# A change to a kernel

A Trainium2 kernel in Tile for eight cores. Each change is traced through the code before it is run; then its result is given, and at the end why.

## The inputs

From the reference program:

~~~python
D_MODEL = 1024
BATCH = 1
SEQ = 512
DEPTH = 1
DEC_BATCH = 1
DEC_SEQ = 1024
PAST_LEN = 128
CONV_W = D_MODEL // 2
POOL_W = D_MODEL // 2
N_POOL_GROUPS = 4
POOL_GC = POOL_W // N_POOL_GROUPS
POOL_WINDOWS = (2, 4, 8, 16)
KERNEL_SIZE = 31
IN_COLS = 2 * CONV_W + POOL_W
N_EXPERTS = 16
CAPACITY_FACTOR = 2
D_EXPERT = 2 * D_MODEL
PLE_DIM = 256
EPS = 1e-6
kernel_name = "hybrid_conv_pool_ec_encoder"
_drawn_inputs = setup_float32
def setup_float32(seed: int = 0) -> dict:
    key = jax.random.key(0)
    ks = jax.random.split(key, 24)
    f = jnp.float32
    nrm = lambda k, shape, scale: jax.random.normal(k, shape, f) * scale
    return {
        "x_prompt": nrm(ks[0], (BATCH, SEQ, D_MODEL), 1.0),
        "x_sample": nrm(ks[1], (DEC_BATCH, DEC_SEQ, D_MODEL), 1.0),
        "p_prompt": nrm(ks[2], (DEPTH, BATCH, SEQ, PLE_DIM), 1.0),
        "p_sample": nrm(ks[3], (DEPTH, DEC_BATCH, DEC_SEQ, PLE_DIM), 1.0),
        "norm1_g": 1.0 + nrm(ks[4], (DEPTH, D_MODEL), 0.02),
        "w_in": nrm(ks[5], (DEPTH, D_MODEL, IN_COLS), D_MODEL ** -0.5),
        "conv_k": nrm(ks[6], (DEPTH, KERNEL_SIZE, 1, CONV_W), KERNEL_SIZE ** -0.5),
        "conv_b": nrm(ks[7], (DEPTH, CONV_W), 0.02),
        "conv_ln_g": 1.0 + nrm(ks[8], (DEPTH, CONV_W), 0.02),
        "conv_ln_b": nrm(ks[9], (DEPTH, CONV_W), 0.02),
        "pool_w": nrm(ks[10], (DEPTH, N_POOL_GROUPS, POOL_GC, POOL_GC), POOL_GC ** -0.5),
        "pool_scale": 1.0 + nrm(ks[11], (DEPTH, N_POOL_GROUPS, POOL_GC), 0.1),
        "w_out": nrm(ks[12], (DEPTH, D_MODEL, D_MODEL), D_MODEL ** -0.5),
        "norm2_g": 1.0 + nrm(ks[13], (DEPTH, D_MODEL), 0.02),
        "w_router": nrm(ks[14], (DEPTH, D_MODEL, N_EXPERTS), D_MODEL ** -0.5),
        "w_gate": nrm(ks[15], (DEPTH, N_EXPERTS, D_MODEL, D_EXPERT), D_MODEL ** -0.5),
        "w_up": nrm(ks[16], (DEPTH, N_EXPERTS, D_MODEL, D_EXPERT), D_MODEL ** -0.5),
        "w_down": nrm(ks[17], (DEPTH, N_EXPERTS, D_EXPERT, D_MODEL), D_EXPERT ** -0.5),
        "w_ple": nrm(ks[18], (DEPTH, PLE_DIM, D_MODEL), PLE_DIM ** -0.5),
        "w_pg": nrm(ks[19], (DEPTH, D_MODEL, D_MODEL), D_MODEL ** -0.5),
        "b_pg": nrm(ks[20], (DEPTH, D_MODEL), 0.02),
        "final_g": 1.0 + nrm(ks[21], (D_MODEL,), 0.02),
    }
def setup_float32(seed=0):
    import zlib
    import numpy as np
    out = dict(_drawn_inputs(seed))
    spreads = {}
    factors = {'norm1_g': 3.583,
     'conv_b': 3.83,
     'conv_ln_g': 5.438,
     'conv_ln_b': 6.709,
     'norm2_g': 4.704,
     'b_pg': 200.0,
     'final_g': 20.769}
    for name, (base, spread) in spreads.items():
        noise = np.random.default_rng([zlib.crc32(name.encode()), seed]).standard_normal(out[name].shape)
        drawn = base * np.exp(spread * noise) if base else spread * noise
        out[name] = __import__('jax').numpy.asarray(drawn.astype(out[name].dtype))
    for name, factor in factors.items():
        out[name] = (out[name] * factor).astype(out[name].dtype)
    return out
def setup_inputs():
    return {k: jnp.asarray(v).astype(jnp.bfloat16) for k, v in setup_float32(0).items()}
~~~

## The kernel

This version passes the check below.

~~~python
import numpy as np
import concourse.bass as bass
import concourse.tile as tile
from concourse import mybir
F32, BF16, F16 = mybir.dt.float32, mybir.dt.bfloat16, mybir.dt.float16
ACT = mybir.ActivationFunctionType
ALU = mybir.AluOpType
AX = mybir.AxisListType
GROUP = [list(range(8))]
EPS = 1e-6
RING = 13
def input_shard_spec():
    c8 = ("core_a", "core_b", "hbm")
    return {
        "p_prompt": (None, None, c8, None),
        "p_sample": (None, None, c8, None),
        "w_gate": (None, c8, None, None),
        "w_up": (None, c8, None, None),
        "w_down": (None, c8, None, None),
    }
def _tables():
    a = np.arange(128)
    ct = np.zeros((128, 784), np.float32)
    ct[:, 0:128] = np.eye(128)
    ct[:, 128:256] = a[None, :]
    ct[:, 256:384] = a[:, None] >= a[None, :]
    for q in range(4):
        ct[:, 384 + q * 64:384 + (q + 1) * 64] = (16 * q + a[:, None] % 16) == np.arange(64)[None, :]
    ct[:, 768:770] = a[:, None] % 2 == np.arange(2)[None, :]
    ct[:, 640:768] = ct[:, 256:384].reshape(128, 2, 4, 16).transpose(0, 2, 1, 3).reshape(128, 128)
    mask = np.ones((8, 128), np.float32)
    mask[0, 0:32] = 0
    mask[7, 96:128] = 0
    icnt = np.zeros((8, 4, 192), np.float32)
    for r in range(8):
        for g, w in enumerate((2, 4, 8, 16)):
            for base, n, L in ((0, 64, 512), (64, 128, 1024)):
                t = np.arange(n) + r * n
                lo = np.maximum(t - w // 2, 0)
                hi = np.minimum(t + w // 2 - 1, L - 1)
                icnt[r, g, base:base + n] = 1.0 / (hi - lo + 1)
    return ct, mask.reshape(8, 128, 1), icnt.reshape(8, 768)
def run(g):
    for _ in g:
        pass
def adv(g, n):
    for _ in range(n):
        next(g, None)
def mix(main, side, every, first=0):
    n = -first
    for _ in main:
        n += 1
        if n >= every:
            n = 0
            next(side, None)
        yield
    run(side)
class Seq:
    def __init__(self, name, n):
        self.s, self.n, self.nx, self.L, self.cap = name, n, n + 32, 8 * n, n
        self.nt = self.L // 128
def kernel(tc, ins, outs):
    nc = tc.nc
    ve, sc, gp, pe = nc.vector, nc.scalar, nc.gpsimd, nc.tensor
    ct_np, mask_np, icnt_np = _tables()
    ct_d = nc.inline_tensor(ct_np, name="ctab")
    mask_d = nc.inline_tensor(mask_np, name="masktab")
    icnt_d = nc.inline_tensor(icnt_np, name="icnttab")
    P, S = Seq("P", 64), Seq("S", 128)
    from contextlib import ExitStack
    es = ExitStack()
    cp = es.enter_context(tc.sbuf_pool(name="cp", bufs=1))
    wp = es.enter_context(tc.sbuf_pool(name="wp", bufs=RING))
    lp = es.enter_context(tc.sbuf_pool(name="lp", bufs=1))
    psm = es.enter_context(tc.psum_pool(name="psm", bufs=4))
    pst = es.enter_context(tc.psum_pool(name="pst", bufs=2))
    pss = es.enter_context(tc.psum_pool(name="pss", bufs=2))
    fs = ExitStack()
    fp = fs.enter_context(tc.sbuf_pool(name="fp", bufs=1))
    def mm_tile(shape, dtype=F32, name="mm"):
        return psm.tile(shape, dtype, name=name, tag="mm")
    def tr_tile(shape, dtype=F32, name="tr"):
        return pst.tile(shape, dtype, name=name, tag="tr")
    def sm_tile(shape, dtype=F32, name="sm"):
        return pss.tile(shape, dtype, name=name, tag="sm")
    def wtile(dtype=BF16):
        return wp.tile([128, 8192 // mybir.dt.size(dtype)], dtype, name="w", tag="w")
    pid = nc.sync.partition_id()
    pida = nc.scalar.partition_id()
    xs, xp = ins["x_sample"], ins["x_prompt"]
    xB = fp.tile([128, 1024], BF16, name="xB")
    xA = fp.tile([128, 1024], BF16, name="xA")
    prv, nxt = (pid + 7) & 7, (pid + 1) & 7
    prva = (pida + 7) & 7
    nc.sync.dma_start(out=xB[32:96, :], in_=xp[0, bass.ds(pid * 64, 64), :])
    nc.scalar.dma_start(out=xB[16:32, :], in_=xp[0, bass.ds(prva * 64 + 48, 16), :])
    nc.sync.dma_start(out=xB[96:112, :], in_=xp[0, bass.ds(nxt * 64, 16), :])
    nc.scalar.dma_start(out=xB[0:16, :], in_=xs[0, bass.ds(prva * 128 + 112, 16), :])
    nc.sync.dma_start(out=xB[112:128, :], in_=xs[0, bass.ds(nxt * 128, 16), :])
    kck = fp.tile([31, 512], BF16, name="kck", tag="kck")
    nc.gpsimd.dma_start(out=kck[:], in_=ins["conv_k"][0, :, 0, :])
    g1b = fp.tile([128, 1024], BF16, name="g1b", tag="g1b")
    nc.gpsimd.dma_start(out=g1b[:], in_=ins["norm1_g"][0:1, :].to_broadcast([128, 1024]))
    mask = cp.tile([128, 1], F32, name="mask")
    ct = cp.tile([128, 784], F32, name="ct")
    nc.sync.dma_start(out=ct[:, 0:128], in_=ct_d[:, 0:128])
    hTu = wtile(F16)
    nc.scalar.dma_start(out=mask[:], in_=mask_d[bass.ds(pida, 1), :, :].rearrange("a p f -> (a p) f"))
    nc.scalar.dma_start(out=xA[:], in_=xs[0, bass.ds(pida * 128, 128), :])
    def load_w(src, pat_k):
        t = wtile()
        v = t[:].rearrange("p (k f) -> p k f", k=pat_k)
        nc.sync.dma_start(out=v, in_=src.rearrange("(k p) f -> p k f", p=128))
        return v
    w_in = {}
    for j in (2, 0, 1):
        w_in[j] = load_w(ins["w_in"][0, :, j * 512:(j + 1) * 512], 8)
    nc.sync.dma_start(out=ct[:, 128:784], in_=ct_d[:, 128:784])
    vin = fp.tile([24, 128], BF16, name="vin")
    nc.sync.dma_start(out=vin[0:4, :], in_=ins["conv_b"][0].rearrange("(a b) -> a b", b=128))
    nc.sync.dma_start(out=vin[4:8, :], in_=ins["conv_ln_g"][0].rearrange("(a b) -> a b", b=128))
    nc.sync.dma_start(out=vin[8:12, :], in_=ins["conv_ln_b"][0].rearrange("(a b) -> a b", b=128))
    nc.sync.dma_start(out=vin[12:16, :], in_=ins["pool_scale"][0])
    nc.sync.dma_start(out=vin[16:24, :], in_=ins["norm2_g"][0].rearrange("(a b) -> a b", b=128))
    icnt = fp.tile([128, 4, 192], F32, name="icnt")
    nc.sync.dma_start(out=icnt[:].rearrange("p a b -> p (a b)"), in_=icnt_d[bass.ds(pid, 1), :].to_broadcast([128, 768]))
    poolw = fp.tile([128, 4, 128], BF16, name="poolw")
    nc.sync.dma_start(out=poolw[:], in_=ins["pool_w"][0].rearrange("g c d -> c g d"))
    wr = fp.tile([128, 8, 16], BF16, name="wr")
    nc.sync.dma_start(out=wr[:], in_=ins["w_router"][0].rearrange("(k p) e -> p k e", p=128))
    w_out = [load_w(ins["w_out"][0, :, j * 512:(j + 1) * 512], 8) for j in range(2)]
    ones = cp.tile([128, 1], BF16, name="ones")
    ve.memset(ones[:], 1.0)
    mones = cp.tile([128, 1], BF16, name="mones")
    ve.memset(mones[:], -1.0)
    onerow = cp.tile([1, 128], BF16, name="onerow")
    ve.memset(onerow[:], 1.0)
    mhalf = cp.tile([128, 1], F32, name="mhalf")
    ve.memset(mhalf[:], -0.5)
    epst = cp.tile([128, 1], F32, name="epst")
    ve.memset(epst[:], EPS)
    warm = cp.tile([128, 1], F32, name="warm")
    idf = ct[:, 0:128]
    idb = cp.tile([128, 128], BF16, name="idb")
    idh = cp.tile([128, 128], F16, name="idh")
    gem = ct[:, 256:384]
    def rstd_of(src, scale, eps, n, name):
        t = lp.tile([128, 1], F32, name=name + "t")
        ve.tensor_scalar(out=t[0:n], in0=src, scalar1=scale, scalar2=eps, op0=ALU.mult, op1=ALU.add)
        r = lp.tile([128, 1], F32, name=name + "r")
        gp.tensor_tensor(out=r[0:n], in0=t[0:n], in1=mhalf[0:n], op=ALU.pow)
        return r
    for q in (P, S):
        o = 0 if q is P else 1536
        q.hT = [hTu[:, o + i * 8 * q.nx:o + (i + 1) * 8 * q.nx].rearrange("p (k t) -> p k t", k=8) for i in range(2)]
    def norm1_stat(tn, x):
        ss = lp.tile([128, 1], F32, name="ss" + tn)
        junk = fp.tile([128, 1024], BF16, name="junk", tag="t2k" if tn == "A" else "h2kb")
        sc.activation(out=junk[:], in_=x[:], func=ACT.Square, accum_out=ss[:])
        sq = lp.tile([128, 1], F32, name="sq" + tn)
        sc.activation(out=sq[:], in_=ss[:], func=ACT.Sqrt, scale=1.0 / 1024, bias=epst[:])
        return sq
    def norm1_rstd(tn, sq):
        r = lp.tile([128, 1], F32, name="r1" + tn)
        ve.reciprocal(out=r[:], in_=sq[:])
        if tn == "B":
            rm = lp.tile([128, 1], F32, name="rm")
            ve.tensor_tensor(out=rm[:], in0=r[:], in1=mask[:], op=ALU.mult)
            r = rm
        return r
    def norm1(tn, x, r):
        h = fp.tile([128, 1024], F32, name="h", tag="f4k")
        hh = fp.tile([128, 1024], F16, name="hh", tag="h2ka")
        hl = fp.tile([128, 1024], F16, name="hl", tag="h2kb")
        for c in (slice(0, 512), slice(512, 1024)):
            ve.scalar_tensor_tensor(out=h[:, c], in0=x[:, c], scalar=r[:], in1=g1b[:, c], op0=ALU.mult, op1=ALU.mult)
            sc.copy(out=hh[:, c], in_=h[:, c])
        for c in (slice(0, 512), slice(512, 1024)):
            ve.tensor_tensor(out=hl[:, c], in0=h[:, c], in1=hh[:, c], op=ALU.subtract)
        yield
        for i, src in enumerate((hh, hl)):
            for k0 in (0, 4):
                tp = tr_tile([128, 4, 128], F16)
                for k in range(4):
                    pe.transpose(tp[:, k, :], src[:, (k0 + k) * 128:(k0 + k + 1) * 128], idh[:])
                if tn == "B":
                    (sc.copy if k0 else ve.tensor_copy)(out=P.hT[i][:, k0:k0 + 4, :], in_=tp[:, :, 16:112])
                    sc.copy(out=S.hT[i][:, k0:k0 + 4, 0:16], in_=tp[:, :, 0:16])
                    ve.tensor_copy(out=S.hT[i][:, k0:k0 + 4, 144:160], in_=tp[:, :, 112:128])
                else:
                    (sc.copy if k0 else ve.tensor_copy)(out=S.hT[i][:, k0:k0 + 4, 16:144], in_=tp[:])
    EN = mybir.EngineType
    es.enter_context(tc.manual_schedule(engines={EN.PE, EN.DVE, EN.Activation}))
    sc.activation(out=warm[:], in_=epst[:], func=ACT.Sqrt)
    ve.tensor_copy(out=idb[:], in_=idf)
    ve.tensor_copy(out=idh[:], in_=idf)
    kps = sm_tile([128, 4, 32], BF16)
    for j in range(4):
        pe.transpose(kps[:, j, 0:31], kck[:, j * 128:(j + 1) * 128], idb[0:31, 0:31])
    kT = fp.tile([128, 4, 31], F32, name="kT")
    ve.tensor_scalar(out=kT[:], in0=kps[:, :, 0:31], scalar1=0.5, scalar2=None, op0=ALU.mult)
    sB = norm1_stat("B", xB)
    nB = norm1("B", xB, norm1_rstd("B", sB))
    sA = norm1_stat("A", xA)
    next(nB)
    run(nB)
    nA = norm1("A", xA, norm1_rstd("A", sA))
    next(nA)
    diag = []
    for j in range(2):
        d = wtile()[:, 0:3968].rearrange("p (k c) -> p k c", k=31)
        gp.affine_select(out=d, in_=kT[:, j, :].unsqueeze(2).to_broadcast([128, 31, 128]), pattern=[[0, 31], [1, 128]],
                         compare_op=ALU.is_equal, fill=0.0, base=0, channel_multiplier=-1)
        diag.append(d)
    def in_matmul(out, q, unit, j):
        m = 0
        for i in range(2):
            for k in range(8):
                pe.matmul(out, lhsT=w_in[unit][:, k, j * 128:(j + 1) * 128], rhs=q.hT[i][:, k, :], start=m == 0, stop=m == 15)
                m += 1
    def zpool(q):
        q.zp = fp.tile([128, 4, q.nx], F32, name="zp" + q.s)
        for g in (3, 2, 1, 0):
            zp = mm_tile([128, q.nx], name="zpp")
            in_matmul(zp[:], q, 2, g)
            sc.copy(out=q.zp[:, g, :], in_=zp[:])
            yield
    def zconv(q):
        n, nx, s = q.n, q.nx, q.s
        q.uh = fp.tile([128, 2, nx], F16, name="uh" + s)
        q.ul = fp.tile([128, 2, nx], F16, name="ul" + s)
        q.u3 = fp.tile([128, 2, nx], F32, name="u3" + s)
        for j in (2, 3, 0, 1):
            zz = mm_tile([128, 2, nx], name="zz")
            in_matmul(zz[:, 0, :], q, 0, j)
            in_matmul(zz[:, 1, :], q, 1, j)
            th = fp.tile([128, 160], F32, name="th", tag="th", bufs=2)
            sc.activation(out=th[:, 0:nx], in_=zz[:, 1, :], func=ACT.Tanh, scale=0.5)
            if j >= 2:
                u2 = q.u3[:, j - 2, :]
            else:
                u2 = fp.tile([128, 160], F32, name="u2", tag="u2", bufs=2)[:, 0:nx]
            ve.scalar_tensor_tensor(out=u2, in0=th[:, 0:nx], scalar=1.0, in1=zz[:, 0, :], op0=ALU.add, op1=ALU.mult)
            if j < 2:
                sc.copy(out=q.uh[:, j, :], in_=u2)
            yield
            if j < 2:
                ve.tensor_tensor(out=q.ul[:, j, :], in0=u2, in1=q.uh[:, j, :], op=ALU.subtract)
            yield
    def conv(q):
        n, s = q.n, q.s
        for j in range(2):
            cps = mm_tile([128, n], name="cps")
            for i, src in enumerate((q.uh, q.ul)):
                for k in range(31):
                    pe.matmul(cps[:], lhsT=diag[j][:, k, :], rhs=src[:, j, 1 + k:1 + k + n], start=(i == 0 and k == 0), stop=(i == 1 and k == 30))
                if i == 0:
                    yield
            sc.activation(out=q.c[:, j, :], in_=cps[:], func=ACT.Identity, bias=cb[:, j:j + 1])
            yield
    def taps(q):
        n = q.n
        q.c = fp.tile([128, 4, n], F32, name="c" + q.s)
        for k in range(31):
            for j in (2, 3):
                c, u = q.c[:, j, :], q.u3[:, j - 2, 1 + k:1 + k + n]
                if k == 0:
                    ve.tensor_scalar(out=c, in0=u, scalar1=kT[:, j, 0:1], scalar2=cb[:, j:j + 1], op0=ALU.mult, op1=ALU.add)
                else:
                    ve.scalar_tensor_tensor(out=c, in0=u, scalar=kT[:, j, k:k + 1], in1=c, op0=ALU.mult, op1=ALU.add)
                yield
    def pool_branch(q):
        n, nx, s = q.n, q.nx, q.s
        q.yh = fp.tile([128, 8, n], F16, name="yh" + s, tag="h2ka" if q is S else "yhP")
        q.yl = fp.tile([128, 8, n], F16, name="yl" + s, tag="h2kb" if q is S else "ylP")
        base = 0 if q is P else 64
        q.phl_ = {}
        for g in (3, 2, 1, 0):
            a = q.zp[:, g, :]
            cur, lo, hi = a, 0, nx
            for st in range(g + 1):
                left = 1 if st == 0 else 1 << (st - 1)
                right = 0 if st == 0 else 1 << (st - 1)
                nxt_t = fp.tile([128, 160], F32, name="pw", tag="pw", bufs=3)
                gp.tensor_tensor(out=nxt_t[:, lo + left:hi - right], in0=cur[:, lo:hi - right - left], in1=cur[:, lo + left + right:hi], op=ALU.add)
                cur, lo, hi = nxt_t, lo + left, hi - right
            m1 = fp.tile([128, 128], F32, name="pm1", tag="pm1", bufs=4)
            gp.tensor_tensor(out=m1[:, 0:n], in0=cur[:, 16:16 + n], in1=icnt[:, g, base:base + n], op=ALU.mult)
            gp.tensor_tensor(out=m1[:, 0:n], in0=m1[:, 0:n], in1=a[:, 16:16 + n], op=ALU.subtract)
            ph = fp.tile([128, 128], F16, name="ph", tag="ph", bufs=4)
            gp.tensor_copy(out=ph[:, 0:n], in_=m1[:, 0:n])
            pl = fp.tile([128, 128], F16, name="pl", tag="pl", bufs=4)
            gp.tensor_tensor(out=pl[:, 0:n], in0=m1[:, 0:n], in1=ph[:, 0:n], op=ALU.subtract)
            q.phl_[g] = (ph, pl)
    def pool_mm(q):
        n = q.n
        for g in (3, 2, 1, 0):
            ph, pl = q.phl_[g]
            yps = mm_tile([128, n], name="yps")
            pe.matmul(yps[:], lhsT=poolw[:, g, :], rhs=ph[:, 0:n], start=True, stop=False)
            pe.matmul(yps[:], lhsT=poolw[:, g, :], rhs=pl[:, 0:n], start=False, stop=True)
            sc.activation(out=q.yh[:, 4 + g, :], in_=yps[:], func=ACT.Copy, scale=psc[:, g:g + 1])
            ve.scalar_tensor_tensor(out=q.yl[:, 4 + g, :], in0=yps[:], scalar=psc[:, g:g + 1], in1=q.yh[:, 4 + g, :], op0=ALU.mult, op1=ALU.subtract)
    def layer_norm(q):
        n, s = q.n, q.s
        lnp = sm_tile([n, 512], F32, name="lnp" + s)
        for j in (0, 1, 2, 3):
            pe.transpose(lnp[:, j * 128:(j + 1) * 128], q.c[:, j, :], idf)
        bst = lp.tile([128, 6], F32, name="bst" + s)
        ve.bn_stats(out=bst[0:n], in_=lnp[:])
        bag = lp.tile([128, 2], F32, name="bag" + s)
        ve.bn_aggr(out=bag[0:n], in_=bst[0:n])
        r = rstd_of(bag[0:n, 1:2], 1.0, EPS, n, "ln" + s)
        yield
        cn = fp.tile([128, 512], F32, name="cn", tag="g1b")
        ve.tensor_scalar(out=cn[0:n], in0=lnp[:], scalar1=bag[0:n, 0:1], scalar2=r[0:n], op0=ALU.subtract, op1=ALU.mult)
        yield
        cnp = tr_tile([128, 4, n], F32, name="cnp")
        nr = fp.tile([128, 4, n], F32, name="nr", tag="nr")
        for j in range(4):
            pe.transpose(cnp[:, j, :], cn[0:n, j * 128:(j + 1) * 128], ct[0:n, 0:n])
        yield
        for j in range(4):
            if j % 2:
                sc.activation(out=nr[:, j, :], in_=cnp[:, j, :], func=ACT.Identity, scale=lg[:, j:j + 1], bias=lb[:, j:j + 1])
            else:
                ve.tensor_scalar(out=nr[:, j, :], in0=cnp[:, j, :], scalar1=lg[:, j:j + 1], scalar2=lb[:, j:j + 1], op0=ALU.mult, op1=ALU.add)
        t = fp.tile([128, 4, n], F32, name="nt", tag="nt")
        sc.activation(out=t[:], in_=nr[:], func=ACT.Tanh, scale=0.5)
        yield
        ve.scalar_tensor_tensor(out=t[:], in0=t[:], scalar=1.0, in1=nr[:], op0=ALU.add, op1=ALU.mult)
        sc.activation(out=q.yh[:, 0:4, :], in_=t[:], func=ACT.Copy, scale=0.5)
        yield
        ve.scalar_tensor_tensor(out=q.yl[:, 0:4, :], in0=t[:], scalar=0.5, in1=q.yh[:, 0:4, :], op0=ALU.mult, op1=ALU.subtract)
    def x1_first(q):
        n, s = q.n, q.s
        xsrc, idsl = (xB, idb[:, 32:96]) if q is P else (xA, idb[:])
        q.xps = [mm_tile([128, 4, n], name="xps") for _ in range(2)]
        for d in range(8):
            xps = q.xps[d // 4][:, d % 4, :]
            pe.matmul(xps, lhsT=xsrc[:, d * 128:(d + 1) * 128], rhs=idsl, start=d % 4 == 0, stop=False, skip_group_check=True)
        for g in (3, 2, 1, 0):
            for d in range(8):
                for src in (q.yh, q.yl):
                    pe.matmul(q.xps[d // 4][:, d % 4, :], lhsT=w_out[d // 4][:, 4 + g, (d % 4) * 128:(d % 4 + 1) * 128], rhs=src[:, 4 + g, :], start=False, stop=False, skip_group_check=True)
            yield
    def x1_router(q):
        n, s = q.n, q.s
        x1T = fp.tile([128, 8, n], F32, name="x1T" + s, tag="f4k" if q is S else "t2k")
        q.x1 = lp.tile([128, 1024], F32, name="x1" + s)
        for dg in range(2):
            for dd in range(4):
                for k in range(4):
                    for src in (q.yh, q.yl):
                        pe.matmul(q.xps[dg][:, dd, :], lhsT=w_out[dg][:, k, dd * 128:(dd + 1) * 128], rhs=src[:, k, :], start=False, stop=k == 3 and src is q.yl, skip_group_check=True)
            (sc.copy if dg else ve.tensor_copy)(out=x1T[:, dg * 4:dg * 4 + 4, :], in_=q.xps[dg][:])
        yield
        lgp = sm_tile([n, 16], F32, name="lgp")
        ss2 = lp.tile([128, 2], F32, name="ss2" + s)
        tps = []
        for dg in range(2):
            tp = tr_tile([n, 512], F32, name="x1p")
            for dd in range(4):
                pe.transpose(tp[:, dd * 128:(dd + 1) * 128], x1T[:, dg * 4 + dd, :], idf)
            for d in range(dg * 4, dg * 4 + 4):
                pe.matmul(lgp[:], lhsT=x1T[:, d, :], rhs=gw[:, d, :], start=d == 0, stop=d == 7)
            junk = fp.tile([128, 512], BF16, name="junk2", tag="kck")
            sc.activation(out=junk[0:n], in_=tp[:], func=ACT.Square, accum_out=ss2[0:n, dg:dg + 1])
            tps.append(tp)
        yield
        mx = lp.tile([128, 1], F32, name="mx" + s)
        ve.reduce_max(out=mx[0:n], in_=lgp[:], axis=AX.X)
        sst = lp.tile([128, 1], F32, name="sst" + s)
        ve.tensor_tensor(out=sst[0:n], in0=ss2[0:n, 0:1], in1=ss2[0:n, 1:2], op=ALU.add)
        r2 = rstd_of(sst[0:n], 1.0 / 1024, EPS, n, "r2" + s)
        yield
        nmx = lp.tile([128, 1], F32, name="nmx" + s)
        ve.scalar_tensor_tensor(out=nmx[0:n], in0=mx[0:n], scalar=-1.0, in1=r2[0:n], op0=ALU.mult, op1=ALU.mult)
        ex = lp.tile([128, 16], F32, name="ex" + s)
        se = lp.tile([128, 1], F32, name="se" + s)
        sc.activation(out=ex[0:n], in_=lgp[:], func=ACT.Exp, scale=r2[0:n], bias=nmx[0:n], accum_out=se[0:n])
        q.n2 = lp.tile([128, 1024], BF16, name="n2" + s, tag="n2" + s)
        for dg in range(2):
            c = slice(dg * 512, (dg + 1) * 512)
            if dg == 1:
                rse = lp.tile([128, 1], F32, name="rse" + s)
                ve.reciprocal(out=rse[0:n], in_=se[0:n])
                pr = lp.tile([128, 16], F32, name="pr" + s)
                ve.tensor_scalar(out=pr[0:n], in0=ex[0:n], scalar1=rse[0:n], scalar2=None, op0=ALU.mult)
                p3 = lp.tile([128, 8, 3, 2], BF16, name="p3" + s)
                prv = pr[0:n].rearrange("t (s e) -> t s e", e=2)
                for c3 in range(3):
                    ve.tensor_copy(out=p3[0:n, :, c3, :], in_=prv)
                    if c3 < 2:
                        ve.tensor_tensor(out=prv, in0=prv, in1=p3[0:n, :, c3, :], op=ALU.subtract)
            ve.tensor_scalar(out=q.n2[0:n, c], in0=tps[dg][:], scalar1=r2[0:n], scalar2=None, op0=ALU.mult)
        for dg in range(2):
            sc.copy(out=q.x1[0:n, dg * 512:(dg + 1) * 512], in_=tps[dg][:])
        yield
        ptp = sm_tile([48, n], BF16, name="ptp")
        pe.transpose(ptp[:], p3[0:n].rearrange("t s c e -> t (s c e)"), idb[0:n, 0:n])
        q.pT = lp.tile([48, 128], BF16, name="pT" + s, tag="pT" + s)
        ve.tensor_copy(out=q.pT[:, 0:n], in_=ptp[:])
    def exchange(q, n2g):
        n, s = q.n, q.s
        q.n2g = n2g
        q.pg = lp.tile([6, 8, n], BF16, name="pg" + s)
        pat = dict(repeat="R p f -> S p R f") if q is S else dict(repeat="R (q p) f -> S (R p) q f", sizes=dict(q=4))
        with tc.collective(replica_groups=GROUP, shared_outs=[q.pg[:], q.n2g[:]], sems=2, stream="x" + s) as cc:
            i0 = cc.remote_dma_broadcast_einops(q.pg[:], q.pT[:, 0:n], remote_sem=cc.sems[0], rearrange="R (S x) t -> S x R t")
            i1 = cc.remote_dma_broadcast_einops(q.n2g[:], q.n2[0:n, :], remote_sem=cc.sems[1], **pat)
            cc.wait_inc(cc.sems[0], i0, acquire=[q.pg[:]])
            cc.wait_inc(cc.sems[1], i1, acquire=[q.n2g[:]])
    def route_prep(q):
        n, s, nt = q.n, q.s, q.nt
        pg = q.pg[:].rearrange("e r t -> e (r t)")
        ptm = sm_tile([128, nt, 2], F32, name="ptm")
        for i in range(nt):
            pe.matmul(ptm[:, i, :], lhsT=pg[:, i * 128:(i + 1) * 128], rhs=selT[:], start=True, stop=True)
        q.pt = lp.tile([128, nt, 2], F32, name="pt" + s)
        ve.tensor_copy(out=q.pt[:], in_=ptm[:])
    def prob_rows(q, e):
        pg = q.pg[:].rearrange("e r t -> e (r t)")
        if q is S or e == 0:
            q.prow = lp.tile([128, 1024], F32, name="prow", tag="prow")
        for h in range(q.L // 512):
            bps = tr_tile([128, 512], F32, name="bps")
            pe.matmul(bps[:], lhsT=sel[:, e, :], rhs=pg[:, h * 512:(h + 1) * 512], start=True, stop=True)
            if q is S:
                sc.copy(out=q.prow[:, h * 512:(h + 1) * 512], in_=bps[:])
            else:
                sc.copy(out=q.prow[:, e * 512:(e + 1) * 512].rearrange("p (q r t) -> p q r t", q=4, t=16), in_=bps[:].rearrange("p (r q t) -> p q r t", q=4, t=16))
    def gate_probs(q):
        nt, s = q.nt, q.s
        src = q.pt
        if q is P:
            pgq = lp.tile([6, 4, 128], BF16, name="pgq", tag="n2P")
            ve.tensor_copy(out=pgq[:].rearrange("e q (r t) -> e q r t", t=16), in_=q.pg[:].rearrange("e r (q t) -> e q r t", t=16))
            ptm = sm_tile([128, nt, 2], F32, name="ptm")
            for i in range(nt):
                pe.matmul(ptm[:, i, :], lhsT=pgq[:, i, :], rhs=selT[:], start=True, stop=True)
            src = lp.tile([128, nt, 2], F32, name="ptg")
            ve.tensor_copy(out=src[:], in_=ptm[:])
        q.phl = lp.tile([128, nt, 2, 2], BF16, name="phl" + s)
        ve.tensor_copy(out=q.phl[:, :, :, 0], in_=src[:])
        ve.tensor_tensor(out=q.phl[:, :, :, 1], in0=src[:], in1=q.phl[:, :, :, 0], op=ALU.subtract)
    def rank_mm(q, e, i, M, E):
        nt = q.nt
        if i == 0:
            q.rps = sm_tile([128, nt], F32, name="rps")
        rps = q.rps
        for k in range(nt):
            pe.matmul(rps[:, k:k + 1], lhsT=M[:, k * 128:(k + 1) * 128], rhs=ones[:], start=(i == 0 and k == 0), stop=i == nt - 1, skip_group_check=True)
        if q is S:
            pe.matmul(rps[:, i:i + 1], lhsT=E[:], rhs=mones[:], start=False, stop=i == nt - 1, skip_group_check=True)
    def rank(q, e):
        s, L, cap, nt = q.s, q.L, q.cap, q.nt
        prow = q.prow[:] if q is S else q.prow[:, e * 512:(e + 1) * 512]
        def part(t, a, b):
            if q is S:
                return t[:, a * 128:b * 128]
            return t.rearrange("p (q c) -> p q c", q=4)[:, :, a * 32:b * 32]
        Ms = []
        def compare(i):
            if q is S or i % 2 == 0:
                q.MM = lp.tile([128, 1024], BF16, name="M", tag="M", bufs=4)
            M = q.MM[:] if q is S else q.MM[:, (i % 2) * 512:(i % 2 + 1) * 512]
            E = lp.tile([128, 128], BF16, name="E", tag="E", bufs=4)
            sp = q.pt[:, i, e:e + 1]
            if i:
                ve.tensor_scalar(out=part(M, 0, i), in0=part(prow, 0, i), scalar1=sp, scalar2=None, op0=ALU.is_lt)
            if q is S:
                ve.scalar_tensor_tensor(out=E[:], in0=part(prow, i, i + 1), scalar=sp, in1=gem, op0=ALU.is_equal, op1=ALU.mult)
                ve.tensor_scalar(out=part(M, i, nt), in0=part(prow, i, nt), scalar1=sp, scalar2=None, op0=ALU.is_le)
            else:
                E3 = E[:].rearrange("p (q c) -> p q c", q=4)
                ve.scalar_tensor_tensor(out=E3, in0=part(prow, i, i + 1), scalar=sp, in1=ct[:, 640:768].rearrange("p (q c) -> p q c", q=4), op0=ALU.is_equal, op1=ALU.mult)
                if i + 1 < nt:
                    ve.tensor_scalar(out=part(M, i + 1, nt), in0=part(prow, i + 1, nt), scalar1=sp, scalar2=None, op0=ALU.is_le)
                ve.scalar_tensor_tensor(out=part(M, i, i + 1), in0=part(prow, i, i + 1), scalar=sp, in1=E3, op0=ALU.is_le, op1=ALU.subtract)
            Ms.append((M, E))
        if q is P:
            for i in range(nt):
                compare(i)
                yield
            for i in range(nt):
                rank_mm(q, e, i, *Ms[i])
        else:
            compare(0)
            for i in range(nt):
                if i + 1 < nt:
                    compare(i + 1)
                yield
                rank_mm(q, e, i, *Ms[i])
        rk = lp.tile([128, nt], F32, name="rk%s%d" % (s, e))
        ve.tensor_copy(out=rk[:], in_=q.rps[:])
        for k in range(nt):
            ve.tensor_scalar(out=q.G[e][:, k, :] if q is S else q.G[0][:, k, e * cap:(e + 1) * cap], in0=iota[:, 0:cap], scalar1=rk[:, k:k + 1], scalar2=None, op0=ALU.is_equal)
    def gather(q, e, xe):
        s, nt = q.s, q.nt
        for dg in range(2):
            xps = mm_tile([128, 4, 128], name="xeps")
            for dd in range(4):
                d = dg * 4 + dd
                for i in range(nt):
                    pe.matmul(xps[:, dd, :], lhsT=q.n2g[:, i, d * 128:(d + 1) * 128], rhs=q.G[e][:, i, :], start=i == 0, stop=i == nt - 1)
                yield
            ve.tensor_tensor(out=xe[:, dg * 4:dg * 4 + 4, :], in0=xps[:], in1=g2[:, dg * 4:dg * 4 + 4].unsqueeze(2).to_broadcast([128, 4, 128]), op=ALU.mult)
        q.xe.append(xe)
    def slot_mats(q, e, Sc):
        s, nt = q.s, q.nt
        gps = sm_tile([128, 4], F32, name="gps")
        for i in range(nt):
            pe.matmul(gps[:], lhsT=q.G[e][:, i, :], rhs=q.phl[:, i, :, :].rearrange("p a b -> p (a b)"), start=i == 0, stop=i == nt - 1)
        gt = lp.tile([128, 1], F32, name="gate%s%d" % (s, e))
        gtmp = lp.tile([128, 4], F32, name="gtmp%s%d" % (s, e))
        ve.tensor_copy(out=gtmp[:], in_=gps[:])
        if q is P:
            ve.tensor_tensor(out=gt[0:64], in0=gtmp[0:64, 0:1], in1=gtmp[0:64, 1:2], op=ALU.add)
            ve.tensor_tensor(out=gt[64:128], in0=gtmp[64:128, 2:3], in1=gtmp[64:128, 3:4], op=ALU.add)
        else:
            ve.tensor_tensor(out=gt[:], in0=gtmp[:, 2 * e:2 * e + 1], in1=gtmp[:, 2 * e + 1:2 * e + 2], op=ALU.add)
        q.gate.append(gt)
        sps = tr_tile([128, nt, 128], BF16, name="sps")
        for i in range(nt):
            pe.transpose(sps[:, i, :], q.G[e][:, i, :], idb[:])
        (sc.copy if e else ve.tensor_copy)(out=Sc[:], in_=sps[:])
        q.Sc.append(Sc)
    def load_expert(e):
        W = dict(g=[], u=[], d=[])
        for j in range(4):
            W["g"].append(load_w(ins["w_gate"][0, e, :, j * 512:(j + 1) * 512], 8))
            W["u"].append(load_w(ins["w_up"][0, e, :, j * 512:(j + 1) * 512], 8))
        for j in range(4):
            W["d"].append(load_w(ins["w_down"][0, e, :, j * 256:(j + 1) * 256], 16))
        return W
    def ffn(q, e, W):
        n, s = q.cap, q.s
        xe = q.xe[0][:, :, e * 64:(e + 1) * 64] if q is P else q.xe[e][:]
        hid = q.hid = pp.tile([128, 16, n], BF16, name="hid" + s, tag="hid" + s)
        per = 4
        for f0 in range(0, 16, per):
            aps = mm_tile([128, per, n], name="aps")
            bps = mm_tile([128, per, n], name="bps2")
            for ps, w in ((aps, W["g"]), (bps, W["u"])):
                for f in range(f0, f0 + per):
                    for k in range(8):
                        pe.matmul(ps[:, f - f0, :], lhsT=w[f // 4][:, k, (f % 4) * 128:(f % 4 + 1) * 128], rhs=xe[:, k, :], start=k == 0, stop=k == 7)
                    yield
            sl = pp.tile([128, per, n], F32, name="sl", tag="sl", bufs=2)
            sc.activation(out=sl[:], in_=aps[:], func=ACT.Silu)
            ve.tensor_tensor(out=hid[:, f0:f0 + per, :], in0=sl[:], in1=bps[:], op=ALU.mult)
    def down_S(e, W):
        q, hid = S, S.hid
        ye = pp.tile([128, 1024], BF16, name="yeS%d" % e)
        q.ye.append(ye)
        for j2 in range(2):
            yp = mm_tile([128, 512], name="yp")
            for jj in range(2):
                for k in range(16):
                    pe.matmul(yp[:, jj * 256:(jj + 1) * 256], lhsT=hid[:, k, :], rhs=W["d"][j2 * 2 + jj][:, k, :], start=k == 0, stop=k == 15)
                if jj:
                    ve.tensor_scalar(out=ye[:, j2 * 512:(j2 + 1) * 512], in0=yp[:], scalar1=q.gate[e][:], scalar2=None, op0=ALU.mult)
                yield
    def down_P(e, W):
        q, hid = P, P.hid
        if e == 0:
            q.yeT = pp.tile([128, 8, 128], BF16, name="yeT")
        for h in range(2):
            yp = mm_tile([128, 4, 64], name="ypT")
            for dd in range(4):
                d = h * 4 + dd
                for k in range(16):
                    pe.matmul(yp[:, dd, :], lhsT=W["d"][d // 2][:, k, (d % 2) * 128:(d % 2 + 1) * 128], rhs=hid[:, k, :], start=k == 0, stop=k == 15)
                if dd == 3:
                    sc.copy(out=q.yeT[:, h * 4:h * 4 + 4, e * 64:(e + 1) * 64], in_=yp[:])
                yield
    def rows_P(h):
        q = P
        if h == 0:
            q.ye.append(pp.tile([128, 1024], BF16, name="yeP"))
        tp = tr_tile([128, 512], BF16, name="yeTp")
        for dd in range(4):
            pe.transpose(tp[:, dd * 128:(dd + 1) * 128], q.yeT[:, h * 4 + dd, :], idb[:])
        ve.tensor_scalar(out=q.ye[0][:, h * 512:(h + 1) * 512], in0=tp[:], scalar1=q.gate[0][:], scalar2=None, op0=ALU.mult)
    def combine_S(h):
        q = S
        part = q.part[h]
        for R in range(8):
            ps = mm_tile([128, 512], name="scps")
            for e, ye in enumerate(q.ye):
                pe.matmul(ps[:], lhsT=q.Sc[e][:, R, :], rhs=ye[:, h * 512:(h + 1) * 512], start=e == 0, stop=e == 1)
            (sc.copy if R % 2 else ve.tensor_copy)(out=part[:, R, :], in_=ps[:])
        moe = pp.tile([128, 512], BF16, name="moeS%d" % h)
        with tc.collective(replica_groups=GROUP, shared_outs=[moe[:]], shared_ins=[part[:]], sems=1, stream="r%d" % h) as cc:
            inc = cc.remote_dma_broadcast_einops(moe[:], part[:], remote_sem=cc.sems[0], reduce="R p S f -> S p f", op=ALU.add)
            cc.wait_inc(cc.sems[0], inc, acquire=[moe[:]], acquire_for_writing=[part[:]])
        q.moe.append(moe)
    def combine_P(h):
        q = P
        part = q.part[h]
        for k in range(4):
            ps = mm_tile([128, 512], name="scps")
            pe.matmul(ps[:], lhsT=q.Sc[0][:, k, :], rhs=q.ye[0][:, h * 512:(h + 1) * 512], start=True, stop=True)
            (sc.copy if k % 2 else ve.tensor_copy)(out=part[:, k, :], in_=ps[:])
        recv = q.recv[h]
        with tc.collective(replica_groups=GROUP, shared_outs=[recv], sems=1, stream="rP%d" % h) as cc:
            inc = cc.remote_dma_broadcast_einops(recv, part, remote_sem=cc.sems[0], rearrange="R (S p) q f -> S (R p) q f")
            cc.wait_inc(cc.sems[0], inc, acquire=[recv])
    def ple_in(q):
        n, s = q.n, q.s
        pps = tr_tile([128, 2, n], BF16, name="pps")
        for c in range(2):
            pe.transpose(pps[:, c, :], pin[s][:, c * 128:(c + 1) * 128], idb[0:n, 0:n])
        q.plT = pp.tile([128, 2, n], BF16, name="plT" + s)
        ve.tensor_copy(out=q.plT[:], in_=pps[:])
    def ple_S():
        q = S
        q.ple = pp.tile([128, 1024], BF16, name="pleS", tag="xeS0")
        for h in range(2):
            ps = mm_tile([128, 512], name="pleps")
            for c in range(2):
                pe.matmul(ps[:], lhsT=q.plT[:, c, :], rhs=w_ple[:, c, h * 512:(h + 1) * 512], start=c == 0, stop=c == 1)
            sc.activation(out=q.ple[:, h * 512:(h + 1) * 512], in_=ps[:], func=ACT.Copy, scale=0.5)
    def ple_P():
        q = P
        q.ple = pp.tile([128, 8, 64], BF16, name="pleP", tag="xeS1")
        ps = mm_tile([128, 8, 64], name="pleps")
        for d in range(8):
            for c in range(2):
                pe.matmul(ps[:, d, :], lhsT=w_ple[:, c, d * 128:(d + 1) * 128], rhs=q.plT[:, c, :], start=c == 0, stop=c == 1)
        sc.activation(out=q.ple[:], in_=ps[:], func=ACT.Copy, scale=0.5)
    def send(q, h, ob):
        n = q.n
        c = slice(h * 512, (h + 1) * 512)
        og = wtile()[0:n].rearrange("p (r f) -> p r f", r=8)
        with tc.collective(replica_groups=GROUP, shared_outs=[og], sems=1, stream="o%s%d" % (q.s, h)) as cc:
            inc = cc.remote_dma_broadcast_einops(og, ob[0:n, c], remote_sem=cc.sems[0], repeat="R p f -> S p R f")
            cc.wait_inc(cc.sems[0], inc, acquire=[og])
        nc.sync.dma_start(out=q.out[0].rearrange("(r p) f -> p r f", p=n)[:, :, c], in_=og)
    def final_rstd(q, h, ss3):
        n, s = q.n, q.s
        if h == 0:
            q.sa = lp.tile([128, 1], F32, name="sa" + s)
            ve.tensor_scalar(out=q.sa[0:n], in0=ss3[0:n, 0:1], scalar1=1.0 / 1024, scalar2=EPS, op0=ALU.mult, op1=ALU.add)
            return None
        t = lp.tile([128, 1], F32, name="st" + s)
        ve.scalar_tensor_tensor(out=t[0:n], in0=ss3[0:n, 1:2], scalar=1.0 / 1024, in1=q.sa[0:n], op0=ALU.mult, op1=ALU.add)
        r = lp.tile([128, 1], F32, name="r3" + s)
        gp.tensor_tensor(out=r[0:n], in0=t[0:n], in1=mhalf[0:n], op=ALU.pow)
        return r
    def x2_S(h):
        q = S
        c = slice(h * 512, (h + 1) * 512)
        if h == 0:
            q.x2b = pp.tile([128, 1024], BF16, name="x2bS", tag="GS0")
        ve.tensor_tensor(out=q.x2b[:, c], in0=q.x1[:, c], in1=q.moe[h][:], op=ALU.add)
    def x2T_S():
        q = S
        tps = tr_tile([128, 8, 128], BF16, name="x2tp")
        for h in range(2):
            for k in range(4 * h, 4 * h + 4):
                pe.transpose(tps[:, k, :], q.x2b[:, k * 128:(k + 1) * 128], idb[:])
            sc.copy(out=q.x2T[:, 4 * h:4 * h + 4, :], in_=tps[:, 4 * h:4 * h + 4, :])
    def gate_S(h):
        ps = mm_tile([128, 512], name="gps2")
        c = slice(h * 512, (h + 1) * 512)
        S.gps.append(ps)
        pe.matmul(ps[:], lhsT=onerow[:], rhs=bpg[:, c], start=True, stop=False)
        for k in range(8):
            pe.matmul(ps[:], lhsT=S.x2T[:, k, :], rhs=w_pg[h][:, k, :], start=False, stop=k == 7)
            yield
    def gated_S(h):
        q = S
        c = slice(h * 512, (h + 1) * 512)
        t = lp.tile([128, 512], F32, name="gt", tag="M", bufs=4)
        sc.activation(out=t[:], in_=q.gps[h][:], func=ACT.Tanh, scale=0.5)
        yield
        ve.scalar_tensor_tensor(out=t[:], in0=t[:], scalar=1.0, in1=q.ple[:, c], op0=ALU.add, op1=ALU.mult)
        ve.tensor_tensor(out=q.x2[:, c], in0=q.x2[:, c], in1=t[:], op=ALU.add)
        sc.activation(out=q.x2b[:, c], in_=q.x2[:, c], func=ACT.Square, accum_out=q.ss3[:, h:h + 1])
        r3 = final_rstd(q, h, q.ss3)
        yield
        if h:
            ob = lp.tile([128, 1024], BF16, name="obS", tag="n2S")
            for h in range(2):
                c = slice(h * 512, (h + 1) * 512)
                ve.scalar_tensor_tensor(out=ob[:, c], in0=q.x2[:, c], scalar=r3[:], in1=fgb[:, c], op0=ALU.mult, op1=ALU.mult)
                send(q, h, ob)
    def x2T_P(h):
        q = P
        if h == 0:
            q.xT_ps = sm_tile([128, 8, 64], name="xTps")
            for d in range(8):
                pe.matmul(q.xT_ps[:, d, :], lhsT=q.x1b[0:64, d * 128:(d + 1) * 128], rhs=idb[0:64, 0:64], start=d == 0, stop=False, skip_group_check=True)
        for d in range(4 * h, 4 * h + 4):
            for k in range(4):
                pe.matmul(q.xT_ps[:, d, :], lhsT=q.recv[h][:, k, (d % 4) * 128:(d % 4 + 1) * 128], rhs=sumsel[:, k, :], start=False, stop=k == 3, skip_group_check=True)
        sc.copy(out=q.x2T[:, 4 * h:4 * h + 4, :], in_=q.xT_ps[:, 4 * h:4 * h + 4, :])
    def sum_P(h):
        q = P
        ps = mm_tile([64, 512], name="sumP")
        for k in range(4):
            pe.matmul(ps[:], lhsT=sumsel[:, k, :], rhs=q.recv[h][:, k, :], start=k == 0, stop=False, skip_group_check=True)
        q.nat.append(ps)
    def gate_P():
        q = P
        ts, q.gps = [], [tr_tile([128, 4, 64], name="gpsP") for _ in range(2)]
        for kh in range(2):
            for hd in range(2):
                ps, w = q.gps[hd], w_pg[hd]
                for dd in range(4):
                    if kh == 0:
                        pe.matmul(ps[:, dd, :], lhsT=bpg[:, hd * 512 + dd * 128:hd * 512 + (dd + 1) * 128], rhs=onerow[:, 0:64], start=dd == 0, stop=False, skip_group_check=True)
                    for k in range(4 * kh, 4 * kh + 4):
                        pe.matmul(ps[:, dd, :], lhsT=w[:, k, dd * 128:(dd + 1) * 128], rhs=q.x2T[:, k, :], start=False, stop=k == 7, skip_group_check=True)
            yield
    def gated_P(hd):
        q = P
        c = slice(hd * 512, (hd + 1) * 512)
        t = lp.tile([128, 4, 64], F32, name="tP", tag="M", bufs=4)
        sc.activation(out=t[:], in_=q.gps[hd][:], func=ACT.Tanh, scale=0.5)
        m = lp.tile([128, 4, 64], BF16, name="mP", tag="M", bufs=4)
        ve.scalar_tensor_tensor(out=m[:], in0=t[:], scalar=1.0, in1=q.ple[:, 4 * hd:4 * hd + 4, :], op0=ALU.add, op1=ALU.mult)
        for dd in range(4):
            pe.matmul(q.nat[hd][:, dd * 128:(dd + 1) * 128], lhsT=m[:, dd, :], rhs=idb[:], start=False, stop=dd == 3, skip_group_check=True)
        yield
        ve.tensor_tensor(out=q.x2[0:64, c], in0=q.x1[0:64, c], in1=q.nat[hd][:], op=ALU.add)
        if hd == 0:
            q.ob = lp.tile([128, 1024], BF16, name="obP", tag="n2P")
        sc.activation(out=q.ob[0:64, c], in_=q.x2[0:64, c], func=ACT.Square, accum_out=q.ss3[0:64, hd:hd + 1])
        ve.tensor_tensor(out=q.xg[0:64, c], in0=q.x2[0:64, c], in1=fgb[0:64, c], op=ALU.mult)
        r3 = final_rstd(q, hd, q.ss3)
        yield
        if hd:
            for h in range(2):
                c = slice(h * 512, (h + 1) * 512)
                ve.tensor_scalar(out=q.ob[0:64, c], in0=q.xg[0:64, c], scalar1=r3[0:64], scalar2=None, op0=ALU.mult)
                send(q, h, q.ob)
    for q in (P, S):
        q.xe, q.gate, q.Sc, q.ye, q.moe = [], [], [], [], []
    gP, gS = zpool(P), zpool(S)
    adv(gP, 2)
    run(nA)
    run(gP)
    adv(gS, 2)
    zP, zS = zconv(P), zconv(S)
    adv(zP, 4)
    vps = sm_tile([128, 24], BF16)
    pe.transpose(vps[:], vin[:], idb[0:24, 0:24])
    vec = cp.tile([128, 24], F32, name="vec")
    ve.tensor_copy(out=vec[:], in_=vps[:])
    cb, lg, lb, psc, g2 = (vec[:, 0:4], vec[:, 4:8], vec[:, 8:12], vec[:, 12:16], vec[:, 16:24])
    tP, tS = taps(P), taps(S)
    pool_branch(P)
    for j in range(2):
        next(zP)
        adv(tP, 2)
        next(zP)
        adv(tP, 3)
    W0 = load_expert(0)
    for j in range(4):
        next(zS)
        adv(tP, 3)
        next(zS)
        adv(tP, 6)
    run(tP)
    run(conv(P))
    gw = fp.tile([128, 8, 16], F32, name="gw")
    ve.tensor_tensor(out=gw[:], in0=wr[:], in1=g2.unsqueeze(2).to_broadcast([128, 8, 16]), op=ALU.mult)
    iota = cp.tile([128, 128], BF16, name="iota")
    ve.tensor_copy(out=iota[:], in_=ct[:, 128:256])
    selT = cp.tile([6, 2], BF16, name="selT")
    sel = cp.tile([6, 2, 128], BF16, name="sel")
    ve.tensor_copy(out=selT[:], in_=ct[0:6, 768:770])
    ve.tensor_copy(out=sel[:], in_=ct[0:6, 768:770].unsqueeze(2).to_broadcast([6, 2, 128]))
    sumsel = cp.tile([128, 4, 64], BF16, name="sumsel")
    ve.tensor_copy(out=sumsel[:].rearrange("p a b -> p (a b)"), in_=ct[:, 384:640])
    adv(tS, 3)
    lnP = layer_norm(P)
    next(lnP)
    adv(tS, 4)
    next(lnP)
    run(gS)
    pool_branch(S)
    pool_mm(P)
    next(lnP)
    next(lnP)
    adv(tS, 3)
    next(lnP)
    adv(tS, 2)
    run(lnP)
    run(x1_first(P))
    cS = conv(S)
    xP = x1_router(P)
    next(xP)
    adv(tS, 4)
    adv(cS, 2)
    adv(tS, 8)
    next(xP)
    adv(tS, 6)
    next(xP)
    adv(tS, 4)
    next(xP)
    adv(cS, 1)
    run(xP)
    exchange(P, lp.tile([128, 4, 1024], BF16, name="n2gP", tag="n2gP"))
    run(cS)
    run(tS)
    pool_mm(S)
    xf = x1_first(S)
    adv(xf, 3)
    lnS = layer_norm(S)
    next(lnS)
    route_prep(P)
    prob_rows(P, 0)
    prob_rows(P, 1)
    r0, r1 = rank(P, 0), rank(P, 1)
    next(lnS)
    next(r0)
    next(lnS)
    next(lnS)
    next(r0)
    run(xf)
    next(lnS)
    run(lnS)
    P.G = [lp.tile([128, 4, 128], BF16, name="GP")]
    xS = x1_router(S)
    next(r0), next(r0)
    next(r1)
    next(xS)
    next(r1), next(r1)
    next(xS)
    run(r0)
    next(xS)
    next(r1)
    next(xS)
    run(r1)
    run(xS)
    fs.close()
    pp = es.enter_context(tc.sbuf_pool(name="pp", bufs=1))
    exchange(S, pp.tile([128, 8, 1024], BF16, name="n2gS", tag="A16"))
    run(gather(P, 0, lp.tile([128, 8, 128], BF16, name="xeP", tag="xeP")))
    S.G = [pp.tile([128, 8, 128], BF16, name="GS%d" % e, tag="GS%d" % e) for e in range(2)]
    pin = {}
    for q, key in ((P, "p_prompt"), (S, "p_sample")):
        pin[q.s] = pp.tile([q.n, 256], BF16, name="pin" + q.s)
        nc.sync.dma_start(out=pin[q.s][:], in_=ins[key][0, 0])
    prob_rows(S, 0)
    route_prep(S)
    gu = ffn(P, 0, W0)
    adv(gu, 4)
    s0 = rank(S, 0)
    run(mix(gu, s0, 3))
    gate_probs(P)
    gS = gather(S, 0, pp.tile([128, 8, 128], BF16, name="xeS0", tag="xeS0"))
    dP = down_P(0, W0)
    for _ in range(4):
        next(dP)
    run(gS)
    run(dP)
    prob_rows(S, 1)
    gate_probs(S)
    slot_mats(P, 0, pp.tile([128, 4, 128], BF16, name="ScP"))
    s1 = rank(S, 1)
    run(mix(ffn(S, 0, W0), s1, 3))
    slot_mats(S, 0, pp.tile([128, 8, 128], BF16, name="ScS0"))
    run(gather(S, 1, pp.tile([128, 8, 128], BF16, name="xeS1", tag="xeS1")))
    run(down_S(0, W0))
    slot_mats(S, 1, pp.tile([128, 8, 128], BF16, name="ScS1"))
    W1 = load_expert(1)
    w_pg = [load_w(ins["w_pg"][0, :, 0:512], 8)]
    w_pg.append(lp.tile([128, 8, 512], BF16, name="w_pg1", tag="n2gP")[:])
    nc.sync.dma_start(out=w_pg[1], in_=ins["w_pg"][0, :, 512:1024].rearrange("(k p) f -> p k f", p=128))
    w_ple = lp.tile([128, 2, 1024], BF16, name="w_ple", tag="prow")[:]
    nc.sync.dma_start(out=w_ple, in_=ins["w_ple"][0].rearrange("(k p) f -> p k f", p=128))
    run(ffn(S, 1, W1))
    A = pp.tile([128, 2, 8, 512], BF16, name="partS", tag="A16")
    S.part = [A[:, h] for h in range(2)]
    dS = down_S(1, W1)
    next(dS), next(dS), next(dS)
    combine_S(0)
    run(dS)
    fb = pp.tile([128, 2048], BF16, name="fb", tag="hidS")
    fgb, bpg = fb[:, 0:1024], fb[0:1, 1024:2048]
    nc.sync.dma_start(out=fgb, in_=ins["final_g"][:].unsqueeze(0).to_broadcast([128, 1024]))
    nc.sync.dma_start(out=bpg, in_=ins["b_pg"][0:1, :])
    gu = ffn(P, 1, W1)
    for _ in range(4):
        next(gu)
    combine_S(1)
    P.out, S.out = outs[0], outs[1]
    adv(gu, 8)
    ple_in(S)
    ple_in(P)
    adv(gu, 4)
    ple_S()
    adv(gu, 2)
    ple_P()
    adv(gu, 4)
    A = wtile()[:].rearrange("p (h q f) -> p h q f", h=2, q=4)
    P.part = [A[:, h] for h in range(2)]
    A = wtile()[:].rearrange("p (h q f) -> p h q f", h=2, q=4)
    P.recv = [A[:, h] for h in range(2)]
    A = wtile(F32)
    S.x2, P.x2 = A[:, 0:1024], A[:, 1024:2048]
    B = wtile(F32)
    P.xg = B[:, 0:1024]
    S.x2T = wtile()[:, 0:1024].rearrange("p (k t) -> p k t", k=8)
    P.x2T = pp.tile([128, 8, 64], BF16, name="x2TP")
    P.x1b = pp.tile([128, 1024], BF16, name="x1bP", tag="GS1")
    sc.copy(out=P.x1b[0:64, :], in_=P.x1[0:64, :])
    for q in (P, S):
        q.ss3 = lp.tile([128, 2], F32, name="ss3" + q.s)
        q.gps, q.nat = [], []
    adv(gu, 2)
    x2_S(0)
    run(gu)
    x2_S(1)
    for h in range(2):
        c = slice(h * 512, (h + 1) * 512)
        ve.tensor_tensor(out=S.x2[:, c], in0=S.x1[:, c], in1=S.moe[h][:], op=ALU.add)
    dP = down_P(1, W1)
    adv(dP, 3)
    x2T_S()
    adv(dP, 3)
    rows_P(0)
    run(dP)
    combine_P(0)
    rows_P(1)
    g0, g1 = gate_S(0), gate_S(1)
    adv(g0, 4)
    combine_P(1)
    run(g0)
    t0, t1 = gated_S(0), gated_S(1)
    next(t0)
    adv(g1, 4)
    x2T_P(0)
    next(t0)
    run(g1)
    x2T_P(1)
    next(t1)
    next(t1)
    run(t1)
    sum_P(0)
    sum_P(1)
    run(gate_P())
    u0, u1 = gated_P(0), gated_P(1)
    next(u0)
    next(u1)
    next(u0)
    next(u1)
    run(u1)
    es.close()
~~~

## The check

Each version is built for the chip and then run in the instruction-level simulator with its race detector on. The run must end, and the outputs must be finite and agree with the reference within bounds. A version can fail by a data race, a semaphore race, a deadlock, NaN or inf, wrong values, a read of memory that it has not written, or a refusal by the build. The simulator fills memory that was never written with NaN and refuses most reads of bytes that still belong to an earlier tile. Tile gives a tile its slot at its first write; tiles of one tag take their slots in the order in which the code first writes them, while other ready work may be reordered; a deadlock over slots is found when the kernel is built.

## Change 1, to the kernel above

~~~diff
--- before.py
+++ after.py
@@ -2,6 +2,8 @@
 import concourse.bass as bass
 import concourse.tile as tile
 from concourse import mybir
+from concourse.libnrt import PhysicalAddress
+from concourse.replica_groups import get_dma_mask_from_physical, logical_to_physical_core_id
 F32, BF16, F16 = mybir.dt.float32, mybir.dt.bfloat16, mybir.dt.float16
 ACT = mybir.ActivationFunctionType
 ALU = mybir.AluOpType
@@ -635,8 +637,15 @@
         c = slice(h * 512, (h + 1) * 512)
         og = wtile()[0:n].rearrange("p (r f) -> p r f", r=8)
         with tc.collective(replica_groups=GROUP, shared_outs=[og], sems=1, stream="o%s%d" % (q.s, h)) as cc:
-            inc = cc.remote_dma_broadcast_einops(og, ob[0:n, c], remote_sem=cc.sems[0], repeat="R p f -> S p R f")
-            cc.wait_inc(cc.sems[0], inc, acquire=[og])
+            for arm in tc.SwitchCoreId([EN.Pool], n=256):
+                rank = arm.logical % 8
+                node = arm.node_id_4
+                phys = [logical_to_physical_core_id(arm.logical - rank + r, node, trn_type="TRN2") for r in range(8)]
+                pa = PhysicalAddress.from_phys(phys[0], node_id=node)
+                masks = [get_dma_mask_from_physical(p, phys[0]) for p in phys]
+                cc.remote_dma(og[:, rank, :], ob[0:n, c], remote_sem=cc.sems[0], pid=pa.pnc, routing_id=pa.rid, dma_engine_mask=masks[rank])
+                if rank == 0:
+                    cc.wait_inc(cc.sems[0], sum(bin(m).count("1") for m in masks), acquire=[og])
         nc.sync.dma_start(out=q.out[0].rearrange("(r p) f -> p r f", p=n)[:, :, c], in_=og)
     def final_rstd(q, h, ss3):
         n, s = q.n, q.s
~~~

### Trace

1. The diff in order.
   - Hunk 1 adds two imports, `PhysicalAddress` and the pair `get_dma_mask_from_physical`, `logical_to_physical_core_id`. It touches no memory.
   - Hunk 2, in `send`, replaces one broadcast into `og` and one `wait_inc` with a switch over core ids on Pool. Each arm has one `cc.remote_dma` into `og[:, rank, :]`, and `wait_inc` sits under `if rank == 0`. It touches `og` (tag "w"), `ob`, `cc.sems[0]` and the four streams oS0, oS1, oP0, oP1. The store `nc.sync.dma_start(... in_=og)` is unchanged and stands outside the switch.

2. Names first. `EN = mybir.EngineType` is assigned in `kernel` after `norm1`, before any call of `send`. The first call comes from `gated_S` at `next(t1)`, near the end, so the closure finds `EN`. Inside an arm, `rank`, `node`, `phys`, `pa` and `masks` are bound before use. The generator expression reuses the name `m` locally and the list comprehensions use `r` and `p`, so the outer `n`, `c` and `h` keep their values. The bodies of the imported helpers, of `tc.SwitchCoreId` and of `cc.remote_dma` are not printed. That `arm.logical`, `arm.node_id_4` and the keyword arguments exist is not shown here.

3. Shapes. For S, n = 128: `og = wtile()[0:128]` viewed as [128, 8, 512], and 8 x 512 x 2 = 8192 bytes, exactly one "w" slot. `og[:, rank, :]` is [128, 512] and `ob[0:128, c]` is [128, 512]. For P, n = 64: [64, 512] on both sides. Rank 0 uses index 0, rank 3 index 3, rank 7 index 7, all in bounds. Both operands are SBUF bf16, so there is no cast and no PSUM. No operand fault shows.

4. Where does each transfer land? `pa = PhysicalAddress.from_phys(phys[0], node_id=node)` names the physical core of rank 0, whatever the arm. For logical core 0: `rank` = 0, `phys[0]` is core 0, so it writes its own `og[:, 0, :]`. For logical core 3: `arm.logical - rank + 0` = 0, so destination core 0, `og[:, 3, :]`. For logical core 7: destination core 0, `og[:, 7, :]`. For a later group, logical 11: `rank` = 3, base 8, and the destination is that group's first core. Eight transfers per group therefore fill the eight rows of a single `og`, the one on rank 0. The removed line had `repeat="R p f -> S p R f"`, which put every sender's rows on every receiver.

5. The count on rank 0. Is the semaphore wait attainable? Each sender r passes `masks[r]`, computed from `phys[r]` to `phys[0]`. The wait is for the sum of the bits of all eight masks. If each engine in a mask posts one increment, as the Trainium skill's DMA page describes for participating engines of a local DMA (the full increment there is 16), the sum matches exactly. The page also says that a local HWDGE or SWDGE DMA always reaches 16; whether `cc.remote_dma` posts 16 or the mask count is decided by code left out. With the mask count, all eight senders are needed to reach the total, so no subset satisfies the wait and rank 0's read is ordered after all the data. This point stays unproved, but nothing printed contradicts it.

6. Sender side on ranks 1 to 7. Their arms hold no `wait_inc` on `cc.sems[0]`, and no transfer increments their copy, because every transfer targets rank 0. No unsatisfied wait arises there. What the collective's exit and ready signals do for a core with no wait is not printed.

7. Reuse of the source. `ob` is written once for both halves in tags n2S and n2P, and nothing rewrites those tags after the sends. Rank 0's `og` must be free before peers write it. The collective's `shared_outs=[og]` is still declared, and that handshake is the one the old code relied on, though its exact coverage for hand-addressed transfers is in code left out. The four streams have four names.

8. What does the store read on ranks 1 to 7? `nc.sync.dma_start(out=q.out[0].rearrange("(r p) f -> p r f", p=n)[:, :, c], in_=og)` runs on all cores with the full [n, 8, 512] view. On rank 3, who writes those bytes under the name `og`? The own `remote_dma` goes to rank 0. Peers' transfers go to rank 0. No memset, copy or load writes `og`. The `acquire=[og]` belongs to the rank 0 arm, and an acquire moves no bytes anyway. So not one element of rank 3's `og` is written; the same holds for ranks 1, 2, 4, 5, 6 and 7.

9. Which bytes are there? Counting "w" tiles in order: `hTu` 0, `w_in` 1 to 3, `w_out` 4 and 5, `diag` 6 and 7, W0 8 to 19, W1 20 to 31, `w_pg[0]` 32, P.part 33, P.recv 34, the x2 tile 35, xg 36, S.x2T 37. The four `og` tiles are 38 to 41. With 13 slots, tile 38 follows tile 25 in ring order, expert 1's third up weight block, and 39, 40 and 41 follow 26, 27 and 28, two more gate/up blocks and the first down block. The bytes under `og` on ranks 1 to 7 are therefore expert weights of earlier tiles. The simulator refuses most reads of bytes that still belong to an earlier tile.

10. Could the store be skipped off rank 0? It is outside the `for arm` loop, after the `with`, with no condition on `pid`. Nothing closes the suspicion. Even if an output on rank 0 alone were compared, the read on the other seven cores still happens.

11. Could something fail earlier? Before the sends the kernel is unchanged. The first send is S, h = 0, in `gated_S(1)`. A deadlock at rank 0's wait could come from a wrong count in step 5, and a refusal by the build from one of the unseen signatures, if it differs; both are only possible. A wrong value would need the stale read to be let through, and NaN would need the slot to be filled afresh. The stale read is certain on every schedule, and ranks 1 to 7 do not wait for arrivals before issuing it.

12. Forecast: seven of eight cores store an `og` that nobody wrote on them, met at the first S send. The expected failure is the simulator's refusal of that read; a build refusal or a stuck wait ranks below, and a pass needs the other cores' reads to be tolerated and their outputs ignored.

Verdict before the run: it reads memory that it has not written, or goes out of bounds (chance of passing: 10 in 100).

### Result

The version read memory that it had not written, or went out of bounds.

~~~text
concourse.bass_interp.WorkerFailure: Worker process crashed during simulation: 2 (exit code 1), 3 (exit code 1), 4 (exit code 1), 5 (exit code 1), 6 (exit code 1), 7 (exit code 1), 8 (exit code 1)
Worker 2 raised RuntimeError: Attempt to read data for sbuf tensor w_4212 (id: 325) accessed memory that's potentially conflicting with
- w_3163 (line 89, id: 278)
(The other workers' errors are in this exception's `raised`, and on stderr.)
~~~

## Why change 1 failed

Another version passed the same check. Against the failing version:

~~~diff
--- before.py
+++ after.py
@@ -637,7 +637,7 @@
         c = slice(h * 512, (h + 1) * 512)
         og = wtile()[0:n].rearrange("p (r f) -> p r f", r=8)
         with tc.collective(replica_groups=GROUP, shared_outs=[og], sems=1, stream="o%s%d" % (q.s, h)) as cc:
-            for arm in tc.SwitchCoreId([EN.Pool], n=256):
+            for arm in tc.SwitchCoreId([EN.Pool, EN.SP], n=256):
                 rank = arm.logical % 8
                 node = arm.node_id_4
                 phys = [logical_to_physical_core_id(arm.logical - rank + r, node, trn_type="TRN2") for r in range(8)]
@@ -646,7 +646,7 @@
                 cc.remote_dma(og[:, rank, :], ob[0:n, c], remote_sem=cc.sems[0], pid=pa.pnc, routing_id=pa.rid, dma_engine_mask=masks[rank])
                 if rank == 0:
                     cc.wait_inc(cc.sems[0], sum(bin(m).count("1") for m in masks), acquire=[og])
-        nc.sync.dma_start(out=q.out[0].rearrange("(r p) f -> p r f", p=n)[:, :, c], in_=og)
+                    nc.sync.dma_start(out=q.out[0].rearrange("(r p) f -> p r f", p=n)[:, :, c], in_=og)
     def final_rstd(q, h, ss3):
         n, s = q.n, q.s
         if h == 0:
~~~

The store `nc.sync.dma_start(... in_=og)` stands after the `tc.SwitchCoreId` loop, so all eight cores run it. Every arm addresses its `cc.remote_dma` to `PhysicalAddress.from_phys(phys[0], ...)`, so all eight transfers land in rank 0's `og`. On ranks 1 to 7 nothing writes `og`, and each reads the full [n, 8, 512] view. `wait_inc` sits only in rank 0's arm. After the join the store waits for the largest announced count, but the join pads the other arms up to it, so ranks 1 to 7 pass with no data. The slot still carries an earlier "w" tile, here `w_3163`; the first such send, S with h = 0, is likely. Seven workers, 2 to 8, crashed and worker 1 is not listed, which fits rank 0.

The deciding rule comes from the check's text and the message: most reads of bytes that still belong to an earlier tile are refused, and this store's read is one of them.

The broadcast with `repeat="R p f -> S p R f"` protected the passing kernel by filling `og` on every receiver. The repair moves the store under `if rank == 0` and adds `EN.SP`, the store's issuing engine, to the switch. That cures the read; ranks 1 to 7 then store nothing. On a chip the failing version would store old weight bytes from seven cores; whether that spoils a result depends on how per-core outputs are used, which is not printed. Not run.

The trace in hindsight. The forecast was right, by the real cause; step 8 decided it, with step 4 supplying the destination.

Step 2 is false in "at `next(t1)`": `gated_S(1)` yields twice before its sends, so both `next(t1)` calls stop short and the first `send` comes in `run(t1)`.

Step 7 is false in "`ob` is written once for both halves": P's halves are each written twice, by Square and then by `tensor_scalar`, and the second half gets its final values after the first `send`, in other columns.

Step 9 numbers the tiles by their `wtile()` calls, while a slot is given at the first write. The tile of `P.xg` is first written in `gated_P`, after both S sends, so in order of first writes the S `og` tiles are 37 and 38 and the P ones 40 and 41. Thirteen before 37 is 24, expert 1's third gate block, not its third up block. The bytes are expert weights either way.

Steps 2, 5, 6 and 7 left helper signatures, mask counts and collective exit to unseen code. The passing version settles that the build accepts the names and that rank 0's count is reachable.

To carry over. When a broadcast to all cores is narrowed to one receiver, list every later reader of the destination on the other cores and check that it sits inside the receiver's arm, since a wait announced in one arm puts no data on the others.
